# A change to a kernel

A Trainium2 kernel in Tile. Each change is traced through the code before it is run; then its result is given, and at the end why.

## The inputs

From the reference program:

~~~python
D_MODEL = 1024
BATCH = 1
SEQ = 4096
DEPTH = 1
DEC_BATCH = 8
DEC_SEQ = 8
PAST_LEN = 4096
PAGE_SIZE = 128
HEAD_DIM = 64
ATTN_HEADS = D_MODEL // 128
KV_HEADS = max(1, ATTN_HEADS // 4)
Q_PER_KV = ATTN_HEADS // KV_HEADS
ATTN_DIM = ATTN_HEADS * HEAD_DIM
KV_DIM = KV_HEADS * HEAD_DIM
WINDOW = 128
ATTN_BLOCK = WINDOW
MEM_HEADS = 4
MEM_DIM = MEM_HEADS * HEAD_DIM
N_MEM = 256
CONV_DIM = D_MODEL - ATTN_DIM - MEM_DIM
CONV_W = 3
CONV_BUF = CONV_W - 1
MIX_DIM = CONV_DIM + ATTN_DIM + MEM_DIM
IN_DIM = 4 * CONV_DIM + 2 * ATTN_DIM + 2 * KV_DIM + 2 * MEM_DIM
RMS_EPS = 1e-6
kernel_name = "hymba_conv_swa_sink_memxattn_step"
_drawn_inputs = setup_inputs
def setup_inputs(seed: int = 0) -> dict:
    key = jax.random.key(seed)
    ks = jax.random.split(key, 20)
    f32 = jnp.float32
    nrm = lambda k, shp, sc: jax.random.normal(k, shp, f32) * sc
    return {
        "x_prompt": nrm(ks[0], (BATCH, SEQ, D_MODEL), 1.0),
        "x_sample": nrm(ks[1], (DEC_BATCH, DEC_SEQ, D_MODEL), 1.0),
        "mem_prompt": nrm(ks[2], (BATCH, N_MEM, D_MODEL), 1.0),
        "cache_win_k": nrm(ks[3], (DEPTH, DEC_BATCH, WINDOW, KV_HEADS, HEAD_DIM), 1.0),
        "cache_win_v": nrm(ks[4], (DEPTH, DEC_BATCH, WINDOW, KV_HEADS, HEAD_DIM), 1.0),
        "state_conv": nrm(ks[5], (DEPTH, DEC_BATCH, CONV_BUF, CONV_DIM), 1.0),
        "cache_mem_k": nrm(ks[6], (DEPTH, DEC_BATCH, N_MEM, MEM_HEADS, HEAD_DIM), 1.0),
        "cache_mem_v": nrm(ks[7], (DEPTH, DEC_BATCH, N_MEM, MEM_HEADS, HEAD_DIM), 1.0),
        "norm_pre": 1.0 + nrm(ks[8], (DEPTH, D_MODEL), 0.05),
        "norm_post": 1.0 + nrm(ks[9], (DEPTH, D_MODEL), 0.05),
        "norm_mem": 1.0 + nrm(ks[10], (DEPTH, D_MODEL), 0.05),
        "w_in": nrm(ks[11], (DEPTH, D_MODEL, IN_DIM), D_MODEL ** -0.5),
        "conv_w": nrm(ks[12], (DEPTH, CONV_W, CONV_DIM), CONV_W ** -0.5),
        "attn_sinks": nrm(ks[13], (DEPTH, ATTN_HEADS), 0.5),
        "w_mem_kv": nrm(ks[14], (DEPTH, D_MODEL, 2 * MEM_DIM), D_MODEL ** -0.5),
        "w_out": nrm(ks[15], (DEPTH, MIX_DIM, D_MODEL), MIX_DIM ** -0.5),
    }
def setup_inputs(seed=0):
    import zlib
    import numpy as np
    out = dict(_drawn_inputs(seed))
    spreads = {}
    factors = {'attn_sinks': 8.0}
    for name, (base, spread) in spreads.items():
        noise = np.random.default_rng([zlib.crc32(name.encode()), seed]).standard_normal(out[name].shape)
        drawn = base * np.exp(spread * noise) if base else spread * noise
        out[name] = jnp.asarray(drawn.astype(out[name].dtype))
    for name, factor in factors.items():
        out[name] = (out[name] * factor).astype(out[name].dtype)
    return out
~~~

## The kernel

This version passes the check below.

~~~python
from contextlib import ExitStack
import concourse.bass as bass
import concourse.tile as tile
from concourse import mybir
from concourse.masks import make_identity
from concourse._compat import with_exitstack
F32 = mybir.dt.float32
F32R = mybir.dt.float32r
U8 = mybir.dt.uint8
AF = mybir.ActivationFunctionType
ALU = mybir.AluOpType
AX = mybir.AxisListType
P = 128
D = 1024
KT = D // P
HD = 64
NS = 64
NB = 8
N0 = 256
NC = 384
NCH = 11
EPS = 1e-6
SCALE = 0.125
NEG = -3.0e38
def chunk_tokens(c):
    return N0 if c == 0 else NC
def chunk_start(c):
    return 0 if c == 0 else N0 + (c - 1) * NC
def f(ap):
    return ap.bitcast(F32)
@with_exitstack
def hybrid_layer(ctx: ExitStack, tc: tile.TileContext, a: dict):
    nc = tc.nc
    TE, V, S, G, DMA = nc.tensor, nc.vector, nc.scalar, nc.gpsimd, nc.sync
    const = ctx.enter_context(tc.tile_pool(name="const", bufs=1))
    wpool = ctx.enter_context(tc.tile_pool(name="wpool", bufs=12))
    rawpool = ctx.enter_context(tc.tile_pool(name="rawpool", bufs=2))
    tiny = ctx.enter_context(tc.tile_pool(name="tiny", bufs=4))
    ps = ctx.enter_context(tc.tile_pool(name="ps", bufs=1, space=bass.MemoryType.PSUM))
    proj = ctx.enter_context(ExitStack())
    hpool = proj.enter_context(tc.tile_pool(name="hpool", bufs=20))
    xpool = proj.enter_context(tc.tile_pool(name="xpool", bufs=2))
    def psum(tag, name):
        return ps.tile([P, 512], F32, tag=tag, name=name, bufs={"z": 2, "s": 3}.get(tag, 1))
    ident = const.tile([P, P], F32, name="ident")
    make_identity(nc, ident)
    ones = const.tile([P, 1], F32, name="ones")
    V.memset(ones, 1.0)
    mhalf = const.tile([P, 4], F32, name="mhalf")
    G.memset(mhalf, -0.5)
    gpre = const.tile([P, KT], F32, name="gpre")
    DMA.dma_start(gpre, a["gpre"])
    gmem = const.tile([P, KT], F32, name="gmem")
    DMA.dma_start(gmem, a["gmem"])
    convw = const.tile([P, 2, 3], F32, name="convw")
    DMA.dma_start(convw, a["convw"])
    sink = const.tile([P, 8], F32, name="sink")
    DMA.dma_start(sink, a["sinks"].partition_broadcast(P))
    nsink = const.tile([P, 8], F32, name="nsink")
    V.tensor_scalar(nsink, sink, -1.0, None, op0=ALU.mult)
    wmask = const.tile([P, 2, P], U8, name="wmask")
    with tc.tile_pool(name="mload", bufs=1) as ml:
        wmf = ml.tile([P, 2, P], F32, name="wmf")
        DMA.dma_start(wmf, a["wmask"])
        G.tensor_copy(wmask, wmf)
    rall = const.tile([P, 33], F32, name="rall")
    zs = const.tile([P, 14, NS], F32, name="zs")
    mix_s = const.tile([P, 8, NS], F32, name="mix_s")
    mixd = [tc.dram_tile([P, 8, chunk_tokens(c)], F32, name=f"mixd{c}") for c in range(NCH)]
    def split(hi, lo, src, hi_engine=S):
        if hi_engine is S:
            S.copy(hi, src)
        else:
            hi_engine.tensor_copy(hi, src)
        V.tensor_tensor(lo, src, f(hi), op=ALU.subtract)
    def load_weight(src, name):
        w = wpool.tile([P, 2, 1024], F32R, tag="w", name=name)
        for i in range(2):
            cs = slice(512 * i, 512 * i + 512)
            raw = rawpool.tile([P, 512], F32, tag="raw", name=f"{name}r{i}")
            DMA.dma_start(raw, src[:, cs])
            split(w[:, 0, cs], w[:, 1, cs], raw)
        return w
    def prep_load(c, ph):
        ns = NS if c == 0 else 0
        n = ns + chunk_tokens(c)
        xh = []
        for half in range(2):
            t = xpool.tile([P, 4, NC], F32, tag="x", name=f"x{ph}_{c}_{half}")
            src = a["xt0"] if c == 0 else a["xt"][c - 1]
            DMA.dma_start(t[:, :, :n], src[:, 4 * half : 4 * half + 4, :])
            xh.append(t)
        return [xh[k // 4][:, k % 4, :n] for k in range(KT)]
    def col_blocks(c):
        if c == 0:
            return [(32, 0, NS), (0, NS, P), (1, NS + P, P)]
        return [(2 + 3 * (c - 1) + i, i * P, P) for i in range(3)]
    class Prep:
        def __init__(self, c, ph, sqpool=None):
            self.c, self.ph, self.sqpool = c, ph, sqpool
            self.n = (NS if c == 0 else 0) + chunk_tokens(c)
            self.h = []
        def load(self):
            self.x = prep_load(self.c, self.ph)
        def squares(self, ks):
            c, n, x, sqpool = self.c, self.n, self.x, self.sqpool
            for k in ks:
                if k == 0:
                    self.acc = sqpool.tile([P, NC], F32, tag="acc", name=f"acc{c}")
                    S.activation(self.acc[:, :n], x[k], AF.Square)
                else:
                    sq = sqpool.tile([P, NC], F32, tag="sq", name=f"sq{c}_{k}")
                    S.activation(sq[:, :n], x[k], AF.Square)
                    G.tensor_tensor(self.acc[:, :n], self.acc[:, :n], sq[:, :n], op=ALU.add)
        def stats(self):
            c = self.c
            ss = psum("r", f"ss{c}")
            ms = tiny.tile([P, 4], F32, tag="ms", name=f"ms{c}")
            for i, (b, off, w) in enumerate(col_blocks(c)):
                TE.matmul(ss[:w, i : i + 1], self.acc[:, off : off + w], ones, start=True, stop=True)
                V.tensor_scalar(ms[:w, i : i + 1], ss[:w, i : i + 1], 1.0 / D, EPS, op0=ALU.mult, op1=ALU.add)
                G.tensor_tensor(rall[:w, b : b + 1], ms[:w, i : i + 1], mhalf[:w, 0:1], op=ALU.pow)
        def spread(self):
            self.rb = psum("r", f"rb{self.ph}_{self.c}")
            for b, off, w in col_blocks(self.c):
                TE.matmul(self.rb[:, off : off + w], rall[:w, b : b + 1].to_broadcast([w, P]), ident[:w, :w], start=True, stop=True)
        def scale(self, ks):
            for k in ks:
                V.scalar_tensor_tensor(self.x[k], self.x[k], gpre[:, k : k + 1], self.rb[:, : self.n], op0=ALU.mult, op1=ALU.mult)
        def split(self, ks):
            n = self.n
            for k in ks:
                hi = hpool.tile([P, NC], F32R, tag="h", name=f"hi{self.ph}_{self.c}_{k}")
                lo = hpool.tile([P, NC], F32R, tag="h", name=f"lo{self.ph}_{self.c}_{k}")
                split(hi[:, :n], lo[:, :n], self.x[k])
                self.h.append((hi[:, :n], lo[:, :n]))
        def all(self):
            self.load()
            if self.sqpool is not None:
                self.squares(range(KT))
                self.stats()
            self.spread()
            for k in range(KT):
                self.scale([k])
                self.split([k])
    class Pipe:
        def __init__(self):
            self.waiting, self.active = [], []
        def add(self, unit):
            self.waiting.append(unit)
        def tick(self):
            self.active = [u for u in self.active if next(u, None) is not None]
            if self.waiting:
                u = self.waiting.pop(0)
                if next(u, None) is not None:
                    self.active.append(u)
        def drain(self):
            while self.waiting or self.active:
                self.tick()
    def project(h, w, n, name, mid=None):
        z = psum("z", name)
        i = 0
        for k in range(KT):
            if k == KT // 2 and mid is not None:
                mid()
            whi = w[:, 0, k * P : (k + 1) * P]
            wlo = w[:, 1, k * P : (k + 1) * P]
            for l, r in ((whi, h[k][0]), (whi, h[k][1]), (wlo, h[k][0])):
                TE.matmul(z[:, :n], l, r, start=i == 0, stop=i == 3 * KT - 1)
                i += 1
        return z
    def silu_gate(dst, z, n):
        S.activation(dst, z[:, :n], AF.Tanh, scale=0.5)
        V.scalar_tensor_tensor(dst, dst, 1.0, z[:, :n], op0=ALU.add, op1=ALU.mult)
    def stack_q(q0, q1, z, n):
        S.copy(q0[0:64, :n], z[0:64, :n])
        S.copy(q1[64:128, :n], z[64:128, :n])
        V.tensor_tensor(q0[64:128, :n], z[0:64, :n], f(q0[0:64, :n]), op=ALU.subtract)
        V.tensor_tensor(q1[0:64, :n], z[64:128, :n], f(q1[64:128, :n]), op=ALU.subtract)
    wx = [load_weight(a["w_in"][i], f"wx{i}") for i in range(12)]
    with ExitStack() as px:
        kv = px.enter_context(tc.tile_pool(name="memkv", bufs=1))
        qp = px.enter_context(tc.tile_pool(name="xq", bufs=4))
        gp = px.enter_context(tc.tile_pool(name="xg", bufs=2))
        cp = px.enter_context(tc.tile_pool(name="conv", bufs=2))
        pp = px.enter_context(tc.tile_pool(name="xp", bufs=3))
        sqp = px.enter_context(tc.tile_pool(name="sq", bufs=1))
        mk = kv.tile([P, 2, 4, 256], F32R, name="mk")
        mv = kv.tile([P, 2, 2, 256], F32R, name="mv")
        def mem_kv():
            acc = [psum("s", f"mem_acc{m}") for m in range(2)]
            ss = [psum("pv", "mem_ss0"), psum("t", "mem_ss1")]
            for k in range(KT):
                xm = pp.tile([P, 256], F32, tag="p", name=f"xm{k}")
                DMA.dma_start(xm, a["memt"][:, k, :])
                wm = pp.tile([P, 512], F32, tag="pt", name=f"wm{k}", bufs=2)
                DMA.dma_start(wm, a["wmem"][:, k, :])
                sq = sqp.tile([P, NC], F32, tag="sq", name=f"msq{k}")
                S.activation(sq[:, :256], xm, AF.Square)
                for m in range(2):
                    TE.matmul(ss[m][:, 0:1], sq[:, m * P : (m + 1) * P], ones, start=k == 0, stop=k == KT - 1)
                V.tensor_scalar(xm, xm, gmem[:, k : k + 1], None, op0=ALU.mult)
                for m in range(2):
                    TE.matmul(acc[m], xm[:, m * P : (m + 1) * P], wm, start=k == 0, stop=k == KT - 1)
            for m in range(2):
                ms = tiny.tile([P, 4], F32, tag="ms", name=f"mms{m}")
                V.tensor_scalar(ms[:, 0:1], ss[m][:, 0:1], 1.0 / D, EPS, op0=ALU.mult, op1=ALU.add)
                rm = tiny.tile([P, 4], F32, tag="ms", name=f"mrm{m}")
                G.tensor_tensor(rm[:, 0:1], ms[:, 0:1], mhalf[:, 0:1], op=ALU.pow)
                o = pp.tile([P, 512], F32, tag="p", name=f"mkv{m}")
                V.tensor_scalar(o, acc[m], rm[:, 0:1], None, op0=ALU.mult)
                DMA.dma_start(a["o_memk"][m * P : (m + 1) * P, :], o[:, 0:256])
                DMA.dma_start(a["o_memv"][m * P : (m + 1) * P, :], o[:, 256:512])
                split(mv[:, 0, m, :], mv[:, 1, m, :], o[:, 256:512])
                t = psum("t", f"mkt{m}")
                for j in range(2):
                    TE.transpose(t[:, j * P : (j + 1) * P], o[:, j * P : (j + 1) * P], ident)
                for h in range(4):
                    j, r = h // 2, (h % 2) * 64
                    src = t[r : r + 64, j * P : (j + 1) * P]
                    for half in range(2):
                        S.copy(mk[half * 64 : half * 64 + 64, 0, h, m * P : (m + 1) * P], src)
                    for half in range(2):
                        V.tensor_tensor(mk[half * 64 : half * 64 + 64, 1, h, m * P : (m + 1) * P], src,
                                        f(mk[r : r + 64, 0, h, m * P : (m + 1) * P]), op=ALU.subtract)
        def xattn_unit(qs, g, b, off, j):
            s = psum("s", f"xs{b}_{j}")
            s3 = s.rearrange("p (h k) -> p h k", h=2)
            for hh in range(2):
                for part in range(2):
                    TE.matmul(s3[:, hh, :], qs[2 * j + hh][:, off : off + P], mk[:, part, 2 * j + hh, :],
                              start=part == 0, stop=part == 1)
            mx = tiny.tile([P, 4], F32, tag="mx", name=f"xmx{b}_{j}")
            V.tensor_reduce(mx[:, 0:2], s3, axis=AX.X, op=ALU.max)
            nm = tiny.tile([P, 4], F32, tag="nm", name=f"xnm{b}_{j}")
            V.tensor_scalar(nm[:, 0:2], mx[:, 0:2], -SCALE, None, op0=ALU.mult)
            den = tiny.tile([P, 4], F32, tag="den", name=f"xden{b}_{j}")
            p = pp.tile([P, 2, 256], F32, tag="p", name=f"xp{b}_{j}")
            for hh in range(2):
                S.activation(p[:, hh, :], s3[:, hh, :], AF.Exp, bias=nm[:, hh : hh + 1], scale=SCALE,
                             accum_out=den[:, hh : hh + 1])
            rd = tiny.tile([P, 4], F32, tag="rd", name=f"xrd{b}_{j}")
            V.reciprocal(rd[:, 0:2], den[:, 0:2])
            for hh in range(2):
                G.tensor_scalar(p[:, hh, :], p[:, hh, :], rd[:, hh : hh + 1], 1.0, op0=ALU.mult, op1=ALU.mult)
            yield 1
            t = psum("t", f"xt{b}_{j}")
            t4 = t.rearrange("p (kt h q) -> p kt h q", kt=2, h=2)
            for hh in range(2):
                for kt in range(2):
                    TE.transpose(t4[:, kt, hh, :], p[:, hh, kt * P : (kt + 1) * P], ident)
            pt = pp.tile([P, 2, 512], F32R, tag="pt", name=f"xpt{b}_{j}", bufs=2)
            split(pt[:, 0, :], pt[:, 1, :], t)
            yield 1
            o = psum("pv", f"xo{b}_{j}")
            i = 0
            for kt in range(2):
                for vp, q in ((0, 0), (0, 1), (1, 0)):
                    TE.matmul(o[:, 0:256], mv[:, vp, kt, j * P : (j + 1) * P], pt[:, q, kt * 256 : (kt + 1) * 256],
                              start=i == 0, stop=i == 5)
                    i += 1
            for hh in range(2):
                r = slice(hh * 64, hh * 64 + 64)
                V.scalar_tensor_tensor(g[r, j, off : off + P], o[r, hh * P : (hh + 1) * P], 0.5,
                                       g[r, j, off : off + P], op0=ALU.mult, op1=ALU.mult)
        ub_prev = [None, None]
        def conv_stage(c, ct, h, n, ns):
            np_ = n - ns
            z_c = project(h, wx[4 * ct], n, f"zcc{c}_{ct}")
            ub = cp.tile([P, 2 + NC], F32, tag=f"ub{ct}", name=f"ub{c}_{ct}")
            S.copy(ub[:, 2 : 2 + np_], z_c[:, ns:n])
            if ns:
                us = cp.tile([P, NB, 10], F32, tag="us", name=f"us{ct}")
                S.copy(us[:, :, 2:10], z_c[:, :ns].rearrange("p (b t) -> p b t", b=NB))
                DMA.dma_start(us[:, :, 0:2], a["convst"][ct])
                V.memset(ub[:, 0:2], 0.0)
            else:
                m = 2 + chunk_tokens(c - 1)
                V.tensor_copy(ub[:, 0:2], ub_prev[ct][:, m - 2 : m])
            ub_prev[ct] = ub
            yield
            z_h = project(h, wx[1 + 4 * ct], n, f"zch{c}_{ct}")
            V.tensor_tensor(ub[:, 2 : 2 + np_], z_h[:, ns:n], ub[:, 2 : 2 + np_], op=ALU.mult)
            acc = cp.tile([P, NC], F32, tag="cacc", name=f"cacc{c}_{ct}")
            parts = [(ub, acc[:, ns:n], np_, None)]
            if ns:
                V.tensor_tensor(us[:, :, 2:10], z_h[:, :ns].rearrange("p (b t) -> p b t", b=NB), us[:, :, 2:10], op=ALU.mult)
                parts.append((us, acc[:, :ns].rearrange("p (b t) -> p b t", b=NB), 8, 1))
                DMA.dma_start(a["o_convs"][ct], us[:, :, 8:10])
            if c == NCH - 1:
                DMA.dma_start(a["o_convp"][ct], ub[:, np_ : np_ + 2])
            for u, dst, m, batched in parts:
                for i in range(3):
                    src = u[:, :, i : i + m] if batched else u[:, i : i + m]
                    if i == 0:
                        V.tensor_scalar(dst, src, convw[:, ct, 0:1], None, op0=ALU.mult)
                    else:
                        V.scalar_tensor_tensor(dst, src, convw[:, ct, i : i + 1], dst, op0=ALU.mult, op1=ALU.add)
            yield
            th = cp.tile([P, NC], F32, tag="th", name=f"cth{c}_{ct}")
            silu_gate(th[:, :n], project(h, wx[2 + 4 * ct], n, f"zcg{c}_{ct}"), n)
            yield
            z_b = project(h, wx[3 + 4 * ct], n, f"zcb{c}_{ct}")
            V.scalar_tensor_tensor(th[:, :n], z_b[:, :n], 0.5, th[:, :n], op0=ALU.mult, op1=ALU.mult)
            G.tensor_tensor(acc[:, :n], acc[:, :n], th[:, :n], op=ALU.mult)
            DMA.dma_start(mixd[c][:, ct, :], acc[:, ns:n])
            if ns:
                V.tensor_copy(mix_s[:, ct, :], acc[:, :ns])
            yield
        pipe = Pipe()
        prep = Prep(0, "x", sqp)
        prep.all()
        done = None
        for c in range(NCH):
            ns = NS if c == 0 else 0
            n = ns + chunk_tokens(c)
            h = prep.h
            nxt = Prep(c + 1, "x", sqp) if c + 1 < NCH else None
            slot = 0
            for ct in range(2):
                for _ in conv_stage(c, ct, h, n, ns):
                    pipe.tick()
                    if nxt is not None:
                        if slot == 1:
                            nxt.load()
                        if 3 <= slot <= 6:
                            nxt.squares([2 * (slot - 3), 2 * (slot - 3) + 1])
                        if slot == 7:
                            nxt.stats()
                            nxt.spread()
                    slot += 1
            pipe.drain()
            if done is not None:
                done()
            g = gp.tile([P, 2, NC], F32, tag="g", name=f"xg{c}")
            for j in range(2):
                silu_gate(g[:, j, :n], project(h, wx[8 + j], n, f"zmg{c}_{j}"), n)
                if nxt is not None:
                    nxt.scale(range(4 * j, 4 * j + 4))
            if ns:
                V.tensor_copy(zs[:, 12:14, :], g[:, :, :ns])
            if c == 0:
                mem_kv()
            qs = []
            for j in range(2):
                if j == 1 and nxt is not None:
                    nxt.split(range(KT))
                z = project(h, wx[10 + j], n, f"zmq{c}_{j}")
                q0 = qp.tile([P, NC], F32R, tag="q", name=f"xq{c}_{j}0")
                q1 = qp.tile([P, NC], F32R, tag="q", name=f"xq{c}_{j}1")
                stack_q(q0, q1, z, n)
                qs += [q0, q1]
                if ns:
                    S.copy(zs[:, 10 + j, :], z[:, :ns])
            for b, off, w in col_blocks(c):
                if w == P:
                    for j in range(2):
                        pipe.add(xattn_unit(qs, g, b, off, j))
            def done(c=c, g=g, ns=ns, n=n):
                DMA.dma_start(mixd[c][:, 2:4, :], g[:, :, ns:n])
            prep = nxt
        pipe.drain()
        done()
    ww = [load_weight(a["w_in"][12 + i], f"ww{i}") for i in range(10)]
    with ExitStack() as pw:
        kp = pw.enter_context(tc.tile_pool(name="wk", bufs=1))
        qp = pw.enter_context(tc.tile_pool(name="wq", bufs=8))
        gp = pw.enter_context(tc.tile_pool(name="wg", bufs=2))
        vp_ = pw.enter_context(tc.tile_pool(name="wv", bufs=4))
        pp = pw.enter_context(tc.tile_pool(name="wp", bufs=2))
        kst = kp.tile([P, 4, P + NC], F32R, name="kst")
        negs = kp.tile([P, 2, P], F32, name="negs")
        G.memset(negs, NEG)
        V.memset(f(kst[:, :, 0:P]), 0.0)
        v_prev = [None]
        def window_unit(b, off, boff, kvh, qs, g, vt, vt_prev):
            first = b == 0
            sm = pp.tile([P, 4, P], F32, tag="sm", name=f"sm{b}_{kvh}")
            for half in range(2):
                s = psum("s", f"ws{b}_{kvh}_{half}")
                s3 = s.rearrange("p (h k) -> p h k", h=2)
                for hh in range(2):
                    for part in range(2):
                        TE.matmul(s3[:, hh, :], qs[2 * (2 * half + hh) + kvh][:, off : off + P],
                                  kst[:, 2 * kvh + part, boff : boff + 2 * P], start=part == 0, stop=part == 1)
                S.copy(sm[:, 2 * half : 2 * half + 2, :], s3[:, :, P : 2 * P])
                V.copy_predicated(sm[:, 2 * half : 2 * half + 2, :], wmask, negs if first else s3[:, :, 0:P])
            mx = tiny.tile([P, 4], F32, tag="mx", name=f"wmx{b}_{kvh}")
            V.tensor_reduce(mx, sm, axis=AX.X, op=ALU.max)
            nm = tiny.tile([P, 4], F32, tag="nm", name=f"wnm{b}_{kvh}")
            V.scalar_tensor_tensor(nm, mx, -SCALE, nsink[:, 4 * kvh : 4 * kvh + 4], op0=ALU.mult, op1=ALU.min)
            es = tiny.tile([P, 4], F32, tag="es", name=f"wes{b}_{kvh}")
            V.tensor_tensor(es, nm, sink[:, 4 * kvh : 4 * kvh + 4], op=ALU.add)
            S.activation(es, es, AF.Exp)
            den = tiny.tile([P, 4], F32, tag="den", name=f"wden{b}_{kvh}")
            for hh in range(4):
                S.activation(sm[:, hh, :], sm[:, hh, :], AF.Exp, bias=nm[:, hh : hh + 1], scale=SCALE,
                             accum_out=den[:, hh : hh + 1])
            V.tensor_tensor(den, den, es, op=ALU.add)
            rd = tiny.tile([P, 4], F32, tag="rd", name=f"wrd{b}_{kvh}")
            V.reciprocal(rd, den)
            for hh in range(4):
                G.tensor_scalar(sm[:, hh, :], sm[:, hh, :], rd[:, hh : hh + 1], 1.0, op0=ALU.mult, op1=ALU.mult)
            yield 1
            t = psum("t", f"wt{b}_{kvh}")
            for hh in range(4):
                TE.transpose(t[:, hh * P : (hh + 1) * P], sm[:, hh, :], ident)
            pt = pp.tile([P, 2, 4, P], F32R, tag="pt", name=f"wpt{b}_{kvh}")
            t3 = t.rearrange("p (h q) -> p h q", h=4)
            split(pt[:, 0], pt[:, 1], t3)
            steps = []
            if not first:
                pv = pp.tile([P, 2, 4, P], F32R, tag="pv", name=f"wpv{b}_{kvh}")
                for part in range(2):
                    G.affine_select(pv[:, part], f(pt[:, part]), pattern=[[0, 4], [-1, P]], compare_op=ALU.is_gt, fill=0.0,
                                    base=0, channel_multiplier=1)
                steps += [(vt_prev[:, x], pv[:, y]) for x, y in ((0, 0), (0, 1), (1, 0))]
            for part in range(2):
                G.affine_select(pt[:, part], f(pt[:, part]), pattern=[[0, 4], [1, P]], compare_op=ALU.is_ge, fill=0.0,
                                base=0, channel_multiplier=-1)
            steps += [(vt[:, x], pt[:, y]) for x, y in ((0, 0), (0, 1), (1, 0))]
            yield 1
            o = psum("pv", f"wo{b}_{kvh}")
            for i, (l, r) in enumerate(steps):
                TE.matmul(o, l, r.rearrange("p h q -> p (h q)"), start=i == 0, stop=i == len(steps) - 1)
            r = slice(kvh * 64, kvh * 64 + 64)
            V.scalar_tensor_tensor(g[r, :, off : off + P], o[r].rearrange("p (h q) -> p h q", h=4), 0.5,
                                   g[r, :, off : off + P], op0=ALU.mult, op1=ALU.mult)
        pipe = Pipe()
        prep = Prep(0, "w")
        prep.all()
        done = None
        for c in range(NCH):
            ns = NS if c == 0 else 0
            n = ns + chunk_tokens(c)
            last = c == NCH - 1
            h = prep.h
            nxt = Prep(c + 1, "w") if not last else None
            g = gp.tile([P, 4, NC], F32, tag="g", name=f"wg{c}")
            for j in range(4):
                z = project(h, ww[j], n, f"zag{c}_{j}", pipe.tick)
                pipe.tick()
                silu_gate(g[:, j, :n], z, n)
            pipe.drain()
            if done is not None:
                done()
            if ns:
                V.tensor_copy(zs[:, 6:10, :], g[:, :, :ns])
            if nxt is not None:
                nxt.load()
                nxt.spread()
            qs = []
            for j in range(4):
                z = project(h, ww[4 + j], n, f"zq{c}_{j}")
                q0 = qp.tile([P, NC], F32R, tag="q", name=f"wq{c}_{j}0")
                q1 = qp.tile([P, NC], F32R, tag="q", name=f"wq{c}_{j}1")
                stack_q(q0, q1, z, n)
                qs += [q0, q1]
                if ns:
                    S.copy(zs[:, j, :], z[:, :ns])
                if nxt is not None:
                    nxt.scale([2 * j, 2 * j + 1])
            z = project(h, ww[8], n, f"zk{c}")
            if c > 0:
                m = chunk_tokens(c - 1)
                V.tensor_copy(kst[:, :, 0:P], f(kst[:, :, m : m + P]))
            for kvh in range(2):
                src = z[kvh * 64 : kvh * 64 + 64, ns:n]
                m = n - ns
                for half in range(2):
                    S.copy(kst[half * 64 : half * 64 + 64, 2 * kvh, P : P + m], src)
                for half in range(2):
                    V.tensor_tensor(kst[half * 64 : half * 64 + 64, 2 * kvh + 1, P : P + m], src,
                                    f(kst[kvh * 64 : kvh * 64 + 64, 2 * kvh, P : P + m]), op=ALU.subtract)
            if ns:
                S.copy(zs[:, 4, :], z[:, :ns])
            if last:
                kl = pp.tile([P, P], F32, tag="kl", name="kl", bufs=1)
                S.copy(kl, z[:, n - P : n])
                DMA.dma_start(a["o_kp"], kl)
            if nxt is not None:
                nxt.split(range(KT))
            z = project(h, ww[9], n, f"zv{c}")
            vT = pp.tile([P, NC], F32, tag="sm", name=f"vT{c}")
            S.copy(vT[:, :n], z[:, :n])
            if ns:
                V.tensor_copy(zs[:, 5, :], vT[:, :ns])
            if last:
                DMA.dma_start(a["o_vp"], vT[:, n - P : n])
            vts = []
            for b, off, w in col_blocks(c):
                if w == P:
                    t = psum("t", f"vtp{b}")
                    TE.transpose(t[:, 0:P], vT[:, off : off + P], ident)
                    vt = vp_.tile([P, 2, P], F32R, tag="v", name=f"vt{b}")
                    split(vt[:, 0, :], vt[:, 1, :], t[:, 0:P])
                    vts.append(vt)
            i = 0
            for b, off, w in col_blocks(c):
                if w == P:
                    for kvh in range(2):
                        pipe.add(window_unit(b, off, off - ns, kvh, qs, g, vts[i], v_prev[0]))
                    v_prev[0] = vts[i]
                    i += 1
            def done(c=c, g=g, ns=ns, n=n):
                DMA.dma_start(mixd[c][:, 4:8, :], g[:, :, ns:n])
            prep = nxt
        pipe.drain()
        done()
    proj.close()
    wo = [load_weight(a["w_out"][k], f"wo{k}") for k in range(KT)]
    with ExitStack() as py:
        yp = py.enter_context(tc.tile_pool(name="yp", bufs=2))
        sp = py.enter_context(tc.tile_pool(name="sp", bufs=1))
        gpost = sp.tile([P, D], F32, name="gpost")
        DMA.dma_start(gpost, a["gpost"].partition_broadcast(P))
        def y_block(b, i):
            if b == 32:
                m, raw = NS, mix_s
                xsrc, dst = a["x_s"], a["o_ys"]
            else:
                m = P
                c = 0 if b < 2 else 1 + (b - 2) // 3
                off = b * P - chunk_start(c)
                raw = yp.tile([P, 8, P], F32, tag="mix", name=f"mix{b}")
                DMA.dma_start(raw, mixd[c][:, :, off : off + P])
                xsrc, dst = a["x_p"][b * P : (b + 1) * P, :], a["o_yp"][b * P : (b + 1) * P, :]
            xr = yp.tile([P, D], F32, tag="xr", name=f"xr{b}")
            DMA.dma_start(xr[:m], xsrc)
            hi = yp.tile([P, 8, P], F32R, tag="mhi", name=f"mhi{b}")
            lo = yp.tile([P, 8, P], F32R, tag="mlo", name=f"mlo{b}")
            split(hi[:, :, :m], lo[:, :, :m], raw)
            st = tiny.tile([P, 4], F32, tag="ms", name=f"yst{b}")
            y = []
            yn = yp.tile([P, D], F32, tag="yn", name=f"yn{b}")
            for half in range(2):
                acc = psum("z" if i % 2 == 0 else "s", f"y{b}_{half}")
                cs = slice(half * 512, half * 512 + 512)
                j = 0
                for k in range(KT):
                    for l, r in ((hi, 0), (lo, 0), (hi, 1)):
                        TE.matmul(acc[:m], l[:, k, :m], wo[k][:, r, cs], start=j == 0, stop=j == 3 * KT - 1)
                        j += 1
                S.activation(yn[:m, cs], acc[:m], AF.Square, accum_out=st[:m, half : half + 1])
                y.append(acc)
            V.tensor_tensor(st[:m, 2:3], st[:m, 0:1], st[:m, 1:2], op=ALU.add)
            V.tensor_scalar(st[:m, 2:3], st[:m, 2:3], 1.0 / D, EPS, op0=ALU.mult, op1=ALU.add)
            G.tensor_tensor(st[:m, 3:4], st[:m, 2:3], mhalf[:m, 0:1], op=ALU.pow)
            for half in range(2):
                cs = slice(half * 512, half * 512 + 512)
                V.scalar_tensor_tensor(yn[:m, cs], y[half][:m], st[:m, 3:4], gpost[:m, cs], op0=ALU.mult, op1=ALU.mult)
                G.tensor_tensor(yn[:m, cs], yn[:m, cs], xr[:m, cs], op=ALU.add)
            DMA.dma_start(dst, yn[:m])
        def transpose_to(dst, srcs, name):
            t = psum("t", name)
            off = 0
            for s_, r in srcs:
                TE.transpose(t[:r, off : off + P], s_, ident)
                off += P
            S.copy(dst, t[: srcs[0][1], :off])
        def sample_mem(sp):
            km = sp.tile([P, 2, NB, 256], F32, name="skm")
            vm = sp.tile([P, 2, NB, 256], F32, name="svm")
            for j in range(2):
                DMA.dma_start(km[:, j], a["cmk"][j])
                DMA.dma_start(vm[:, j], a["cmv"][j])
            qb = sp.tile([P, 2, NB, 32], F32, name="sqm")
            G.memset(qb, 0.0)
            for j in range(2):
                for hh in range(2):
                    r = slice(hh * 64, hh * 64 + 64)
                    V.tensor_copy(qb[r, j, :, (2 * j + hh) * 8 : (2 * j + hh) * 8 + 8],
                                  zs[r, 10 + j, :].rearrange("p (b t) -> p b t", b=NB))
            s = psum("r", "sms")
            s3 = s.rearrange("p (h k) -> p h k", h=2)
            for b in range(NB):
                rows = slice(32 * (b % 4), 32 * (b % 4) + 32)
                for j in range(2):
                    TE.matmul(s3[rows, b // 4, :], qb[:, j, b, :], km[:, j, b, :], start=j == 0, stop=j == 1,
                              tile_position=(0, 32 * (b % 4)))
            mx = tiny.tile([P, 4], F32, tag="mx", name="smmx")
            V.tensor_reduce(mx[:, 0:2], s3, axis=AX.X, op=ALU.max)
            nm = tiny.tile([P, 4], F32, tag="nm", name="smnm")
            V.tensor_scalar(nm[:, 0:2], mx[:, 0:2], -SCALE, None, op0=ALU.mult)
            den = tiny.tile([P, 4], F32, tag="den", name="smden")
            p = sp.tile([P, 2, 256], F32, name="smp")
            for i in range(2):
                S.activation(p[:, i, :], s3[:, i, :], AF.Exp, bias=nm[:, i : i + 1], scale=SCALE, accum_out=den[:, i : i + 1])
            rd = tiny.tile([P, 4], F32, tag="rd", name="smrd")
            V.reciprocal(rd[:, 0:2], den[:, 0:2])
            for i in range(2):
                V.tensor_scalar(p[:, i, :], p[:, i, :], rd[:, i : i + 1], None, op0=ALU.mult)
            pt = sp.tile([P, 2, 2, P], F32, name="smpt")
            transpose_to(pt.rearrange("p a b c -> p (a b c)"),
                         [(p[:, bh, kt * P : (kt + 1) * P], P) for kt in range(2) for bh in range(2)], "smt")
            o = psum("pv", "smo")
            o4 = o.rearrange("p (j b c) -> p j b c", j=2, b=NB)
            for j in range(2):
                for b in range(NB):
                    for kt in range(2):
                        c0 = 32 * (b % 4)
                        TE.matmul(o4[:, j, b, :], vm[:, kt, b, j * P : (j + 1) * P], pt[:, kt, b // 4, c0 : c0 + 32],
                                  start=kt == 0, stop=kt == 1)
            for j in range(2):
                for hh in range(2):
                    r = slice(hh * 64, hh * 64 + 64)
                    c0 = (2 * j + hh) * 8
                    V.scalar_tensor_tensor(mix_s[r, 2 + j, :].rearrange("p (b t) -> p b t", b=NB), o4[r, j, :, c0 : c0 + 8], 0.5,
                                           zs[r, 12 + j, :].rearrange("p (b t) -> p b t", b=NB), op0=ALU.mult, op1=ALU.mult)
        def sample_window(sp):
            kc = sp.tile([P, NB, P], F32, name="skc")
            vc = sp.tile([P, NB, P], F32, name="svc")
            DMA.dma_start(kc, a["cwk"])
            DMA.dma_start(vc, a["cwv"])
            msk = sp.tile([P, 4, 192], U8, name="smask")
            neg = sp.tile([P, 4, 192], F32, name="sneg")
            DMA.dma_start(neg, a["smask"])
            G.tensor_copy(msk, neg)
            scol = sp.tile([P, 2], F32, name="scol")
            DMA.dma_start(scol[:, 0:1], a["sinkcol"])
            V.tensor_scalar(scol[:, 1:2], scol[:, 0:1], -1.0, None, op0=ALU.mult)
            G.memset(neg, NEG)
            qb = sp.tile([P, NB, 64], F32, name="sqw")
            G.memset(qb, 0.0)
            for j in range(4):
                for kvh in range(2):
                    r = slice(kvh * 64, kvh * 64 + 64)
                    c0 = (kvh * 4 + j) * 8
                    V.tensor_copy(qb[r, :, c0 : c0 + 8], zs[r, j, :].rearrange("p (b t) -> p b t", b=NB))
            vn = sp.tile([64, P], F32, name="svn")
            transpose_to(vn, [(zs[:, 5, :], 64)], "svnt")
            sm = sp.tile([P, 4, 192], F32, name="ssm")
            for half in range(2):
                s = psum("r", f"sws{half}")
                s3 = s.rearrange("p (h k) -> p h k", h=2)
                for i in range(2):
                    pr = 2 * half + i
                    for b2 in range(2):
                        TE.matmul(s3[b2 * 64 : b2 * 64 + 64, i, 0:P], qb[:, 2 * pr + b2, :], kc[:, 2 * pr + b2, :],
                                  start=True, stop=True, tile_position=(0, 64 * b2))
                    TE.matmul(s3[:, i, P:192], qb[:, 2 * pr : 2 * pr + 2, :].rearrange("p b c -> p (b c)"), zs[:, 4, :],
                              start=True, stop=True)
                S.copy(sm[:, 2 * half : 2 * half + 2, :], s3[:, :, 0:192])
            V.copy_predicated(sm, msk, neg)
            mx = tiny.tile([P, 4], F32, tag="mx", name="swmx")
            V.tensor_reduce(mx, sm, axis=AX.X, op=ALU.max)
            nm = tiny.tile([P, 4], F32, tag="nm", name="swnm")
            V.tensor_scalar(nm, mx, -SCALE, scol[:, 1:2], op0=ALU.mult, op1=ALU.min)
            es = tiny.tile([P, 4], F32, tag="es", name="swes")
            S.activation(es, nm, AF.Exp, bias=scol[:, 0:1])
            den = tiny.tile([P, 4], F32, tag="den", name="swden")
            for i in range(4):
                S.activation(sm[:, i, :], sm[:, i, :], AF.Exp, bias=nm[:, i : i + 1], scale=SCALE, accum_out=den[:, i : i + 1])
            V.tensor_tensor(den, den, es, op=ALU.add)
            rd = tiny.tile([P, 4], F32, tag="rd", name="swrd")
            V.reciprocal(rd, den)
            for i in range(4):
                V.tensor_scalar(sm[:, i, :], sm[:, i, :], rd[:, i : i + 1], None, op0=ALU.mult)
            pt = sp.tile([P, 4, P], F32, name="swpt")
            transpose_to(pt.rearrange("p a b -> p (a b)"), [(sm[:, i, 0:P], P) for i in range(4)], "swt0")
            ptn = sp.tile([64, 4, P], F32, name="swptn")
            transpose_to(ptn.rearrange("p a b -> p (a b)"), [(sm[:, i, P:192], 64) for i in range(4)], "swt1")
            o = psum("pv", "swo")
            o3 = o.rearrange("p (b c) -> p b c", b=NB)
            for b in range(NB):
                c0 = (b % 2) * 64
                TE.matmul(o3[:, b, :], vc[:, b, :], pt[:, b // 2, c0 : c0 + 64], start=True, stop=False)
                TE.matmul(o3[:, b, :], vn, ptn[:, b // 2, c0 : c0 + 64], start=False, stop=True)
            for j in range(4):
                for kvh in range(2):
                    r = slice(kvh * 64, kvh * 64 + 64)
                    c0 = (kvh * 4 + j) * 8
                    V.scalar_tensor_tensor(mix_s[r, 4 + j, :].rearrange("p (b t) -> p b t", b=NB), o3[r, :, c0 : c0 + 8], 0.5,
                                           zs[r, 6 + j, :].rearrange("p (b t) -> p b t", b=NB), op0=ALU.mult, op1=ALU.mult)
            DMA.dma_start(a["o_kn"], zs[:, 4:6, :])
            DMA.dma_start(a["o_kc"], a["cwk_nat"])
            DMA.dma_start(a["o_vc"], a["cwv_nat"])
        for i in range(33):
            if i == 4:
                with tc.tile_pool(name="smem", bufs=1) as pool:
                    sample_mem(pool)
            if i == 8:
                with tc.tile_pool(name="swin", bufs=1) as pool:
                    sample_window(pool)
            y_block(i if i < 24 else (32 if i == 24 else i - 1), i)
_OUTS = {
    "o_yp": (4096, 1024), "o_ys": (64, 1024), "o_memk": (256, 256), "o_memv": (256, 256),
    "o_convp": (2, 128, 2), "o_convs": (2, 128, 8, 2), "o_kp": (128, 128), "o_vp": (128, 128),
    "o_kn": (128, 2, 64), "o_kc": (8, 120 * 128), "o_vc": (8, 120 * 128),
}
def _layout(np, i):
    x_p = i["x_prompt"][0]
    x_s = i["x_sample"].reshape(64, 1024)
    def tr(x):
        return x.T.reshape(8, 128, -1).transpose(1, 0, 2)
    o = {}
    o["x_p"], o["x_s"] = x_p, x_s
    o["xt0"] = tr(np.concatenate([x_s, x_p[:256]], 0))
    o["xt"] = np.stack([tr(x_p[256 + 384 * c : 640 + 384 * c]) for c in range(10)])
    w = i["w_in"][0]
    cols = []
    cat = np.arange
    for ct in range(2):
        for base in (256, 512, 768, 0):
            cols.append(base + 128 * ct + cat(128))
    for base in (2560, 2304):
        for j in range(2):
            cols.append(base + 128 * j + cat(128))
    pair = [np.concatenate([64 * j + cat(64), 64 * (j + 4) + cat(64)]) for j in range(4)]
    cols += [1792 + q for q in pair]
    cols += [1024 + q for q in pair]
    cols += [1536 + cat(128), 1664 + cat(128)]
    o["w_in"] = np.stack([w[:, c].reshape(8, 128, 128).transpose(1, 0, 2).reshape(128, 1024) for c in cols])
    rows = np.concatenate([cat(256), 768 + cat(256)] + [256 + q for q in pair])
    o["w_out"] = i["w_out"][0][rows].reshape(8, 128, 1024)
    o["memt"] = tr(i["mem_prompt"][0])
    o["wmem"] = i["w_mem_kv"][0].reshape(8, 128, 512).transpose(1, 0, 2)
    o["gpre"] = i["norm_pre"][0].reshape(8, 128).T
    o["gmem"] = i["norm_mem"][0].reshape(8, 128).T
    o["gpost"] = i["norm_post"][0]
    o["convw"] = i["conv_w"][0].reshape(3, 2, 128).transpose(2, 1, 0)
    o["sinks"] = i["attn_sinks"][0]
    o["sinkcol"] = np.tile(np.repeat(i["attn_sinks"][0], 8), 2).reshape(128, 1)
    o["convst"] = i["state_conv"][0].reshape(8, 2, 2, 128).transpose(2, 3, 0, 1)
    ck, cv = i["cache_win_k"][0], i["cache_win_v"][0]
    o["cwk"] = ck.reshape(8, 128, 128).transpose(2, 0, 1)
    o["cwv"] = cv.reshape(8, 128, 128).transpose(1, 0, 2)
    o["cwk_nat"] = ck[:, 8:].reshape(8, 120 * 128)
    o["cwv_nat"] = cv[:, 8:].reshape(8, 120 * 128)
    o["cmk"] = i["cache_mem_k"][0].reshape(8, 256, 2, 128).transpose(2, 3, 0, 1)
    o["cmv"] = i["cache_mem_v"][0].reshape(8, 2, 128, 256).transpose(1, 2, 0, 3)
    q, k = np.arange(128)[:, None], np.arange(128)[None, :]
    o["wmask"] = np.repeat((k > q)[:, None, :], 2, 1).astype(np.float32)
    row = np.arange(128)
    b2, t = row // 64, row % 8
    bad = np.ones((128, 4, 192), np.float32)
    for pr in range(4):
        bad[:, pr, :128] = np.arange(128)[None, :] <= t[:, None]
        nb, nt = np.arange(64) // 8, np.arange(64) % 8
        bad[:, pr, 128:] = ~((nb[None, :] == 2 * pr + b2[:, None]) & (nt[None, :] <= t[:, None]))
    o["smask"] = bad
    return {k_: np.ascontiguousarray(v_) for k_, v_ in o.items()}
def kernel(**inputs):
    import numpy as _np
    import concourse.bacc as _bacc
    import concourse.tile as _tile
    from concourse import mybir as _mybir
    from concourse.bass_utils import run_bass_kernel_spmd as _run
    lay = _layout(_np, {k: _np.asarray(v) for k, v in inputs.items()})
    nc = _bacc.Bacc("TRN2", target_bir_lowering=False, num_devices=1)
    arrays, args = {}, {}
    for name, arr in lay.items():
        arrays[f"in_{name}"] = arr
        args[name] = nc.dram_tensor(f"in_{name}", arr.shape, _mybir.dt.from_np(arr.dtype), kind="ExternalInput").ap()
    for name, shape in _OUTS.items():
        args[name] = nc.dram_tensor(name, shape, _mybir.dt.float32, kind="ExternalOutput").ap()
    with _tile.TileContext(nc) as tc:
        hybrid_layer(tc, args)
    r = _run(nc, [arrays], core_ids=[0])
    g = {n: _np.asarray(r.results[0][n]) for n in _OUTS}
    kn = g["o_kn"]
    def new_rows(i):
        return kn[:, i].reshape(2, 64, 8, 8).transpose(2, 3, 0, 1)
    win_ks = _np.concatenate([g["o_kc"].reshape(8, 120, 2, 64), new_rows(0)], 1)[None]
    win_vs = _np.concatenate([g["o_vc"].reshape(8, 120, 2, 64), new_rows(1)], 1)[None]
    return (
        g["o_yp"].reshape(1, 4096, 1024),
        g["o_ys"].reshape(8, 8, 1024),
        g["o_kp"].T.reshape(1, 1, 128, 2, 64).copy(),
        g["o_vp"].T.reshape(1, 1, 128, 2, 64).copy(),
        g["o_convp"].transpose(2, 0, 1).reshape(1, 1, 2, 256).copy(),
        g["o_memk"].reshape(1, 1, 256, 4, 64),
        g["o_memv"].reshape(1, 1, 256, 4, 64),
        win_ks,
        win_vs,
        g["o_convs"].transpose(2, 3, 0, 1).reshape(1, 8, 2, 256).copy(),
    )
~~~

## The check

Each version is built for the chip and then run in the instruction-level simulator with its race detector on. The run must end, and the outputs must be finite and agree with the reference within bounds. A version can fail by a data race, a semaphore race, a deadlock, NaN or inf, wrong values, a read of memory that it has not written, or a refusal by the build. The simulator fills memory that was never written with NaN and refuses most reads of bytes that still belong to an earlier tile. Tile gives a tile its slot at its first write; tiles of one tag take their slots in the order in which the code first writes them, while other ready work may be reordered; a deadlock over slots is found when the kernel is built.

## Change 1, to the kernel above

~~~diff
--- before.py
+++ after.py
@@ -366,14 +366,13 @@
         kp = pw.enter_context(tc.tile_pool(name="wk", bufs=1))
         qp = pw.enter_context(tc.tile_pool(name="wq", bufs=8))
         gp = pw.enter_context(tc.tile_pool(name="wg", bufs=2))
-        vp_ = pw.enter_context(tc.tile_pool(name="wv", bufs=4))
+        vp_ = pw.enter_context(tc.tile_pool(name="wv", bufs=8))
         pp = pw.enter_context(tc.tile_pool(name="wp", bufs=2))
-        kst = kp.tile([P, 4, P + NC], F32R, name="kst")
         negs = kp.tile([P, 2, P], F32, name="negs")
         G.memset(negs, NEG)
-        V.memset(f(kst[:, :, 0:P]), 0.0)
         v_prev = [None]
-        def window_unit(b, off, boff, kvh, qs, g, vt, vt_prev):
+        k_prev = None
+        def window_unit(b, off, boff, kvh, qs, kst, g, vt, vt_prev):
             first = b == 0
             sm = pp.tile([P, 4, P], F32, tag="sm", name=f"sm{b}_{kvh}")
             for half in range(2):
@@ -436,34 +435,14 @@
             last = c == NCH - 1
             h = prep.h
             nxt = Prep(c + 1, "w") if not last else None
-            g = gp.tile([P, 4, NC], F32, tag="g", name=f"wg{c}")
-            for j in range(4):
-                z = project(h, ww[j], n, f"zag{c}_{j}", pipe.tick)
-                pipe.tick()
-                silu_gate(g[:, j, :n], z, n)
-            pipe.drain()
-            if done is not None:
-                done()
-            if ns:
-                V.tensor_copy(zs[:, 6:10, :], g[:, :, :ns])
-            if nxt is not None:
-                nxt.load()
-                nxt.spread()
-            qs = []
-            for j in range(4):
-                z = project(h, ww[4 + j], n, f"zq{c}_{j}")
-                q0 = qp.tile([P, NC], F32R, tag="q", name=f"wq{c}_{j}0")
-                q1 = qp.tile([P, NC], F32R, tag="q", name=f"wq{c}_{j}1")
-                stack_q(q0, q1, z, n)
-                qs += [q0, q1]
-                if ns:
-                    S.copy(zs[:, j, :], z[:, :ns])
-                if nxt is not None:
-                    nxt.scale([2 * j, 2 * j + 1])
-            z = project(h, ww[8], n, f"zk{c}")
+            kst = wpool.tile([P, 2, 1024], F32R, tag="w", name=f"kst{c}").rearrange("p a (b k) -> p (a b) k", b=2)
+            z = project(h, ww[0], n, f"zk{c}")
             if c > 0:
                 m = chunk_tokens(c - 1)
-                V.tensor_copy(kst[:, :, 0:P], f(kst[:, :, m : m + P]))
+                V.tensor_copy(kst[:, :, 0:P], f(k_prev[:, :, m : m + P]))
+            else:
+                V.memset(f(kst[:, :, 0:P]), 0.0)
+            k_prev = kst
             for kvh in range(2):
                 src = z[kvh * 64 : kvh * 64 + 64, ns:n]
                 m = n - ns
@@ -478,30 +457,59 @@
                 kl = pp.tile([P, P], F32, tag="kl", name="kl", bufs=1)
                 S.copy(kl, z[:, n - P : n])
                 DMA.dma_start(a["o_kp"], kl)
-            if nxt is not None:
-                nxt.split(range(KT))
-            z = project(h, ww[9], n, f"zv{c}")
-            vT = pp.tile([P, NC], F32, tag="sm", name=f"vT{c}")
+            pipe.tick()
+            z = project(h, ww[1], n, f"zv{c}")
+            vT = pp.tile([P, NC], F32, tag="vT", name=f"vT{c}", bufs=1)
             S.copy(vT[:, :n], z[:, :n])
             if ns:
                 V.tensor_copy(zs[:, 5, :], vT[:, :ns])
             if last:
                 DMA.dma_start(a["o_vp"], vT[:, n - P : n])
+            pipe.tick()
+            qs = []
             vts = []
-            for b, off, w in col_blocks(c):
-                if w == P:
-                    t = psum("t", f"vtp{b}")
-                    TE.transpose(t[:, 0:P], vT[:, off : off + P], ident)
-                    vt = vp_.tile([P, 2, P], F32R, tag="v", name=f"vt{b}")
-                    split(vt[:, 0, :], vt[:, 1, :], t[:, 0:P])
-                    vts.append(vt)
+            for j in range(4):
+                z = project(h, ww[2 + j], n, f"zq{c}_{j}")
+                q0 = qp.tile([P, NC], F32R, tag="q", name=f"wq{c}_{j}0")
+                q1 = qp.tile([P, NC], F32R, tag="q", name=f"wq{c}_{j}1")
+                stack_q(q0, q1, z, n)
+                qs += [q0, q1]
+                if ns:
+                    S.copy(zs[:, j, :], z[:, :ns])
+                if j == 0:
+                    for b, off, w in col_blocks(c):
+                        if w == P:
+                            t = psum("t", f"vtp{b}")
+                            TE.transpose(t[:, 0:P], vT[:, off : off + P], ident)
+                            vt = vp_.tile([P, 2, P], F32R, tag="v", name=f"vt{b}")
+                            split(vt[:, 0, :], vt[:, 1, :], t[:, 0:P])
+                            vts.append(vt)
+                if j < 3:
+                    pipe.tick()
+            pipe.drain()
+            if done is not None:
+                done()
+            if nxt is not None:
+                nxt.load()
+                nxt.spread()
+            g = gp.tile([P, 4, NC], F32, tag="g", name=f"wg{c}")
             i = 0
             for b, off, w in col_blocks(c):
                 if w == P:
                     for kvh in range(2):
-                        pipe.add(window_unit(b, off, off - ns, kvh, qs, g, vts[i], v_prev[0]))
+                        pipe.add(window_unit(b, off, off - ns, kvh, qs, kst, g, vts[i], v_prev[0]))
                     v_prev[0] = vts[i]
                     i += 1
+            for j in range(4):
+                if j == 3 and nxt is not None:
+                    nxt.split(range(KT))
+                z = project(h, ww[6 + j], n, f"zag{c}_{j}")
+                silu_gate(g[:, j, :n], z, n)
+                if nxt is not None and j < 3:
+                    nxt.scale([(0, 1, 2), (3, 4, 5), (6, 7)][j])
+                pipe.tick()
+            if ns:
+                V.tensor_copy(zs[:, 6:10, :], g[:, :, :ns])
             def done(c=c, g=g, ns=ns, n=n):
                 DMA.dma_start(mixd[c][:, 4:8, :], g[:, :, ns:n])
             prep = nxt
@@ -707,9 +715,9 @@
         for j in range(2):
             cols.append(base + 128 * j + cat(128))
     pair = [np.concatenate([64 * j + cat(64), 64 * (j + 4) + cat(64)]) for j in range(4)]
+    cols += [1536 + cat(128), 1664 + cat(128)]
+    cols += [1024 + q for q in pair]
     cols += [1792 + q for q in pair]
-    cols += [1024 + q for q in pair]
-    cols += [1536 + cat(128), 1664 + cat(128)]
     o["w_in"] = np.stack([w[:, c].reshape(8, 128, 128).transpose(1, 0, 2).reshape(128, 1024) for c in cols])
     rows = np.concatenate([cat(256), 768 + cat(256)] + [256 + q for q in pair])
     o["w_out"] = i["w_out"][0][rows].reshape(8, 128, 1024)
~~~

### Trace

1. Hunks, in order.
 - Pools: `wv` goes from 4 to 8 slots. `kst` leaves `wk`, and its head memset goes with it. `window_unit` gains a `kst` parameter, and `k_prev` is new.
 - Chunk loop, top: the four gate projections, drain, `done()`, `load`/`spread` and the q projections are removed here. A per-chunk `kst` is taken from `wpool` tag `w`; K uses `ww[0]`.
 - Carry: it reads `k_prev`; chunk 0 memsets columns 0:128 instead.
 - V: `ww[1]`; `vT` gets its own tag with one slot; ticks follow K and V.
 - Q: `ww[2+j]`, with the V transposes placed after j=0 and ticks for j<3. Then come drain, `done()`, `nxt.load()` and `nxt.spread()`.
 - Gates: `g` is allocated, units are added to the pipe, then gates are projected with `ww[6+j]`, each trip ending in a tick. `zs[:, 6:10]` is copied afterwards.
 - Layout: column order becomes K, V, q, gate.

2. Weights. `cols` has 8 conv entries and 4 memory entries, then index 12 is K (1536), 13 is V (1664), 14 to 17 are q (1024 base) and 18 to 21 are gates (1792 base). `ww[i]` loads `w_in[12 + i]`, so `ww[0]`, `ww[1]`, `ww[2+j]` and `ww[6+j]` match. `o["w_in"]` is the only consumer of the order.

3. `kst` shape. The tile is [128, 2, 1024] F32R, 8192 bytes. The view `p a (b k) -> p (a b) k` with b=2 gives [128, 4, 512], equal to the old P + NC = 512. Strides merge evenly (512 per row, 1024 per a). `kst[:, 2*kvh+part, boff:boff+256]` reaches at most 256+256 = 512. In bounds.

4. `w` slots. Twelve slots; 10 `ww` tiles stay live, so two remain for `kst`. Is `kst{c}` held too long? `kst0` is last read by chunk 0's units and by the carry copy in chunk 1. `kst2` is first written in chunk 2, and chunk 1's `pipe.drain()` precedes it in the code. So `kst0`'s readers are all emitted before `kst2`, and none of them depends on `kst2`. `wo` loads come after the loop, when `ww` and `kst` readers have been emitted.

5. Carry bytes. Chunk 1 copies `k_prev[:, :, 256:384]`, which in chunk 0 coordinates is P+128 to P+256, the last block; columns 128:384 were written by `S.copy` and `V.tensor_tensor` for all four rows. A middle chunk copies 384:512, the last block of 384 tokens. Written in every case.

6. q and V slots. `wq` has 8 slots and each chunk writes 8. Do chunk c's units still need chunk c's q when chunk c+1 rewrites them? Only a unit's first stage reads `qs`. Chunk 0 has 4 units and 4 gate ticks, so all have started. A middle chunk has 6: four start in the gate loop, then the tick after K and the tick after V start the fifth and sixth, before the first `q0` write. `wv` holds at most 3 + 3 + 1 live tiles of 8. `vT`'s single slot is read by the transposes and by the final DMA, all emitted before the next write.

7. Gate loop and pipe, by hand, chunk 0. The pipe is empty on entry, since nothing was added before. `col_blocks(0)` gives blocks 0 (off 64) and 1 (off 192), so four units are added: u0 = block 0, kvh 0. `window_unit` has three stages separated by two `yield 1`. `tick` advances active units, then starts one waiting unit.
 - j=0: `silu_gate(g[:, 0, :320])`, tick 1: u0 runs stage 1.
 - j=1: `g[:, 1]` written, tick 2: u0 runs stage 2, u1 stage 1.
 - j=2: `g[:, 2]` written, tick 3: u0 runs stage 3.
 - j=3: `g[:, 3]` written, tick 4: u1 runs stage 3.

8. What does u0's stage 3 touch at tick 3? `V.scalar_tensor_tensor(g[r, :, off : off + P], o[r]..., 0.5, g[r, :, off : off + P], ...)` with r = 0:64, off = 64. The colon over the second axis covers all four heads 0 to 3. `g[0:64, 3, 64:192]` is an input here, and the only line writing that column of `g` beforehand would be `silu_gate(g[:, 3, :n], z, n)`, which the code emits in the next trip. No memset of `g` exists. In the old order all four `silu_gate` calls came before `pipe.add` of that chunk's units, and units ran during the next chunk.

9. Can Tile's dependency tracking rescue this by delaying the read? Dependencies follow the order in which the code emits instructions: the read in tick 3 comes before the j=3 write, so the later Tanh is held as a write-after-read behind the unit, not the other way. No scheduling order lets the gate of head 3 come first. So u0 reads 64 partitions × 128 columns of `g` that no instruction has written in this tile.

10. What lies in those bytes? `g` is the first `wg` tile, [128, 4, 384], 6144 bytes per partition; head 3 begins at byte 4608. The `px` pools closed before `pw` opened, so space there may have held `xq`, `xg` or similar tiles: `negs` (1024) and `wq` (12288) stand before `wg`, and `px` used well beyond 20 KiB from its start. The exact address is not printed. Either the bytes belong to an earlier tile, whose read the simulator refuses, or they are untouched and hold NaN. Both are a read of this tile's unwritten memory.

11. Consequence if the run went on: the j=3 `silu_gate` begins with `S.activation(dst, ..., AF.Tanh)`, which overwrites `g[:, 3]` afresh. Block 0, kvh 0, head 3 would then carry the bare gate without attention. So a NaN would be erased in that head, and the visible residue would be wrong values. Middle chunks repeat it: u0 finishes at tick 3 of the gate loop again, while u1 and later see all four heads.

12. `split` at j=3. `hpool` has 20 slots, 16 held by `h`. The first two pairs fit; the rest wait for the j=3 matmuls, which release `h` tile by tile. Those matmuls need a `z` slot, freed by j=1's `silu_gate`, emitted before the split. No cycle. `nxt.scale` covers k 0 to 7 by j=2, ahead of the split, and `rb` in bank `r` is written by `spread` before.

13. Space: `wv` grows 4 × 1024 bytes and `vT` 1536, while `wk` loses 8192. A net fall.

14. Weighing. Slots, K carry, layout and space hold. The certain fault, on every schedule, is u0's third stage reading `g[0:64, 3, 64:192]` one trip before it is written, in chunk 0. It is met before any output comparison, so wrong values stand second. NaN noticed as such is the nearest rival, should the bytes be fresh. The forecast is a read of unwritten or foreign memory.

Verdict before the run: it reads memory that it has not written, or goes out of bounds (chance of passing: 3 in 100).

### Result

The version read memory that it had not written, or went out of bounds.

~~~text
RuntimeError: Attempt to read data for sbuf tensor wg0_7675 (id: 954) accessed memory that's potentially conflicting with
  - xg10_6982 (line 335, id: 850)
  - xq10_01_7063 (line 350, id: 852)
~~~

## Trying a fix

Steps 8 to 10 found this: `wg0_7675` (id 954) is chunk 0's `g`, whose unwritten head 3 still lies on earlier tiles `xg10_6982` (line 335, id 850) and `xq10_01_7063` (line 350, id 852). The third tick must follow the j=3 `silu_gate`; four starts must remain.

~~~diff
--- before.py
+++ after.py
@@ -508,5 +508,7 @@
                 if nxt is not None and j < 3:
                     nxt.scale([(0, 1, 2), (3, 4, 5), (6, 7)][j])
-                pipe.tick()
+                if j > 0:
+                    pipe.tick()
+            pipe.tick()
             if ns:
                 V.tensor_copy(zs[:, 6:10, :], g[:, :, :ns])
~~~

The ticks now follow j=1, j=2, j=3 and the loop, so u0's third stage comes after all four gates are written, in every chunk. Four units still start here; the ticks after K and V start the fifth and sixth before `wq` is rewritten. No tile or byte is added. The remaining risk is a slot wait around the split at j=3, or a later fault that the early stop hid; both look small. Chance of passing: 90 in 100.

The patched version passed the check.

The run confirms that the moved ticks cure the read; the patched version was not run on a chip. Units queued before the gates, per-chunk `kst` and the new projection order stay. Given up is the first unit's start beside trip j=0; the second and third ticks slip by one trip each, and the fourth still follows trip j=3. "four starts must remain" is too strong: in chunk 0 two starts in the gate loop are enough, since the ticks after K and V would start its other two units before `wq` is rewritten, and in a middle chunk another tick before the q projections could start a missing unit.

## Why change 1 failed

The deciding rule comes from the check: a tile's bytes should be read only after that tile has been written there, and most reads of bytes that still belong to an earlier tile are refused, this one among them. Before the change all four `silu_gate` calls of a chunk preceded `pipe.add`, so no count of ticks could bring a unit to its third stage too soon.

By the code a chip would be harmed too (not run): the later Tanh overwrites head 3, so that head of each chunk's first block, kvh 0, keeps the bare gate without attention.

The trace in hindsight. Steps 7 and 8 decided it, and step 9 rightly shows that no schedule saves the read.

The open doubt of step 10, whether the bytes belonged to an earlier tile or were fresh, is settled by the message in favour of earlier tiles. The wrong values of step 11 are a later consequence of the same fault, not a second one; no run shows them. The patched version does not have the fault, and no second fault showed behind it.

To carry over. When generator stages are queued before or among the loop that fills a buffer, count ticks by hand and compare the trip in which the stage reading the whole buffer runs with the trip that writes its last slice.
